# A change to a kernel

A Trainium2 kernel in raw Bass. Each change is traced through the code before it is run; then its result is given, and at the end why.

## The inputs

From the reference program:

~~~python
D_MODEL = 1024
BATCH = 1
SEQ = 512
DEPTH = 1
PLE_DIM = 256
D_MIX = D_MODEL
W_GRP = D_MIX // 4
N_HEADS_GRP = 4
HEAD_DIM = W_GRP // N_HEADS_GRP
GMLP_CHUNK = 128
RGLRU_CONV = 4
RGLRU_C = 8.0
HGRN_CHUNK = 64
POOL_WINDOWS = (2, 4, 8, 16)
D_FF = 2816
FFN_CONV = 3
EPS = 1e-6
COLS_A = 2 * W_GRP
COLS_B = 2 * W_GRP
COLS_C = 4 * W_GRP
COLS_D = W_GRP
OFF_B = COLS_A
OFF_C = OFF_B + COLS_B
OFF_D = OFF_C + COLS_C
D_PROJ = OFF_D + COLS_D
DEPTH_2 = 2
HEAD_DIM_2 = 64
ATTN_Q_HEADS = 8
ATTN_KV_HEADS = 2
ATTN_GROUP = ATTN_Q_HEADS // ATTN_KV_HEADS
ATTN_WIDTH = ATTN_Q_HEADS * HEAD_DIM_2
ATTN_KV_WIDTH = ATTN_KV_HEADS * HEAD_DIM_2
WINDOW = 128
ATTN_BLOCK = 128
RWKV_HEADS = 8
RWKV_WIDTH = RWKV_HEADS * HEAD_DIM_2
DECAY_LORA = 64
ICLR_LORA = 64
GATE_LORA = 128
RWKV_SIZES = (RWKV_WIDTH, RWKV_WIDTH, RWKV_WIDTH, DECAY_LORA, ICLR_LORA, GATE_LORA)
RWKV_COLS = sum(RWKV_SIZES)
RWKV_LN_EPS = 64e-5
RET_HEADS = 8
RET_WIDTH = RET_HEADS * HEAD_DIM_2
RET_CHUNK = 128
def setup_inputs(seed=0):
    out = dict(first_inputs(seed))
    for name, value in second_inputs(seed + 1).items():
        if name != "x":
            out[name + "_2"] = value
    return out
def setup_inputs(seed=0):
    import zlib
    import numpy as np
    out = dict(_drawn_inputs(seed))
    spreads = {}
    factors = {'a_ln_g': 8.0,
     'a_ln_b': 7.787,
     'b_ba': 8.0,
     'b_bx': 8.0,
     'c_norm_g': 5.286,
     'norm2_g': 2.71,
     'norm3_g': 26.327,
     'attn_q_norm_g_2': 8.0,
     'attn_k_norm_g_2': 8.0,
     'attn_sinks_2': 147.906,
     'rwkv_w2_2': 8.0,
     'rwkv_a0_2': 3.614,
     'rwkv_k_k_2': 7.183,
     'rwkv_k_a_2': 5.912,
     'rwkv_lnx_g_2': 6.065,
     'rwkv_lnx_b_2': 5.984,
     'norm2_g_2': 2.706}
    for name, (base, spread) in spreads.items():
        noise = np.random.default_rng([zlib.crc32(name.encode()), seed]).standard_normal(out[name].shape)
        drawn = base * np.exp(spread * noise) if base else spread * noise
        out[name] = jnp.asarray(drawn.astype(out[name].dtype))
    for name, factor in factors.items():
        out[name] = (out[name] * factor).astype(out[name].dtype)
    return out
~~~

## The kernel

This version passes the check below. Parts that the changes do not touch are left out, as marked.

~~~python
from contextlib import ExitStack
import numpy as np
import concourse.bass as bass
from concourse import mybir
F32, F32R, U32 = mybir.dt.float32, mybir.dt.float32r, mybir.dt.uint32
ACT, ALU = mybir.ActivationFunctionType, mybir.AluOpType
AX = mybir.AxisListType
P = 128
T = 512
NT = T // P
D = 1024
DC = D // P
LAYERS = 2
HD = 64
CH = 64
FFC = 2816 // P
# ... lines 17 to 20 left out
B1_IN, X_OUT, O_PAIRS, PE_PAIRS = 9, 4, 24, 8
# ... lines 22 to 28 left out
U_CW, U_CB, U_BA, U_BX, U_LAM, U_CN, U_DS, U_FW, U_FB = 0, 8, 10, 12, 14, 16, 18, 20, 20 + 3 * 2 * FFC
U_N = U_FB + 2 * FFC
def shape_constants():
# ... lines 32 to 53 left out
    row, col = (i % CH)[:, None], np.arange(CH)[None, :]
# ... lines 55 to 58 left out
    lev = [(i[:, None] // (2 * m) == i[None, :] // (2 * m)) & (i[:, None] % (2 * m) < m) & (i[None, :] % (2 * m) >= m)
           for m in (1, 2, 4, 8, 16, 32, 64)]
# ... lines 61 to 80 left out
def build(nc, dram, out):
    ctx = ExitStack()
    with ctx:
        at = [16512]
# ... lines 85 to 106 left out
        y_hi, _ = place("y_hi", (DC, T), F32R)
        y_lo, _ = place("y_lo", (DC, T), F32R)
        m1 = {}
# ... lines 110 to 113 left out
        def states(n):
            return z[:, 8 + n // 2, (n % 2) * 2 * P:(n % 2 + 1) * 2 * P]
        att, _ = place("att", (2, 2, 4, P))
        sml, _ = place("sml", (64,))
        assert at[0] <= 229376, at[0]
        at[0] = base
# ... lines 120 to 122 left out
        at[0] = base
        for name, shape in RETAT:
            K[name], _ = place(name, shape)
        at[0] = max(end, at[0])
# ... lines 127 to 153 left out
        at[0] = scratch
# ... lines 155 to 162 left out
        at[0] = mixer
# ... lines 164 to 169 left out
        at[0] = mixer
# ... lines 171 to 174 left out
        at[0] = max(end_rt, at[0])
        an["k"], _ = place("an_k", (2, P + T))
        assert at[0] <= 229376, at[0]
        at[0] = mixer
# ... lines 179 to 182 left out
        bank = [ctx.enter_context(nc.psum_tensor(f"bank{s}", [P, T], F32)) for s in range(6)]
# ... lines 184 to 194 left out
        y_ready, x_in, squared = sem("y_ready"), [sem(f"x_in{c}") for c in range(DC)], sem("squared")
# ... lines 196 to 199 left out
        s1 = {n: sem("b1_" + n) for n in (
            "z", "vT", "iev", "act1", "vn", "wm", "sv", "conv", "ri", "sig", "la", "ea", "mlt", "scan", "hx", "rh", "hl", "qs", "lv",
            "ex", "qk", "sc", "scev", "sca", "free", "ed", "edx", "kh", "qe", "khT", "khv", "o", "kv", "st", "on", "os", "osq", "pool", "dwy", "sqr",
            "gel", "sil")}
# ... lines 204 to 277 left out
        def _(pool):
# ... lines 279 to 328 left out
            top, low, both = slice(0, HD), slice(HD, P), slice(0, P)
# ... lines 330 to 354 left out
            split_pair((4, 4), B1_IN + 3)
            split(X_OUT, (4, 4), B1_IN + X_OUT)
            I = ffn_split(B1_IN + 2 * X_OUT)
            split(PE_PAIRS, (DC, 2), I)
            with pool.Fori(0, LAYERS) as l:
# ... lines 360 to 362 left out
                for j in range(4):
                    high_part(0, I + 2 * j + 1, DC * P)
                    for lev in range(1, 6):
                        if lev == 3:
                            low_part(0, I + 2 * j + 1, DC * P)
                        elif lev == 4:
                            high_part(1, I + 2 * j + 1, DC * P)
                        elif lev == 5:
                            low_part(1, I + 2 * j + 1, DC * P)
                        if lev == 1:
                            pool.wait_ge(s2["scev"], l * 16 + 4 * j + 2)
                        elif lev > 2:
# ... lines 375 to 392 left out
        def _(pe):
# ... lines 394 to 398 left out
            def slot(s, I, a, chunks, early=False):
                hi, lo = a
                if early:
                    pe.wait_ge(w_half[s], I + 1)
                else:
                    pe.wait_ge(w_split[s], I + 2)
                pe.wait_ge(acc_free[s], I + 1)
                pe.sem_inc(pe_turn, 1)
                n = len(chunks)
                for m, v in ((0, hi), (0, lo), (1, hi)):
                    w = (w_hi, w_lo)[m]
                    if early and m == 1:
                        pe.wait_ge(w_split[s], I + 2)
                        pe.sem_inc(pe_turn, 1)
                    for k, c in enumerate(chunks):
                        last = mm(acc[s][:], w[:, s, k * P:(k + 1) * P], v[:, c, :], v is hi and m == 0 and k == 0, m == 1 and k == n - 1)
                    if v is lo:
                        last.then_inc(hi_done[s], 1)
                last.then_inc(slot_done[s], 1)
            def late(s, I, a, chunks, ready, count, order=None):
# ... lines 419 to 422 left out
                for i, k in enumerate(order or range(n)):
                    w, c = slice(k * P, (k + 1) * P), chunks[k]
                    pe.wait_ge(ready, count + i + 1)
# ... lines 426 to 431 left out
            def normed(pairs, I, count, stat):
                late(0, I, xg, full, xg_ready, count)
                stats(stat)
                slot(1, I, xg, full)
                slots(pairs - 1, I + 1, xg, full)
# ... lines 437 to 441 left out
            def hid_slots(I, n, count, ahead=0):
                if not ahead:
                    late(0, I, hid, range(n), hid_ready, count)
                    slot(1, I, hid, range(n))
                else:
                    pe.wait_ge(w_split[0], I + 2)
                    pe.wait_ge(acc_free[0], I + 1)
                    for k in range(n - 1):
                        pe.wait_ge(hid_ready, count + k + 1)
# ... lines 451 to 455 left out
                    pe.wait_ge(hid_ready, count + n)
# ... lines 457 to 464 left out
            def slots(pairs, I0, a, chunks):
                with pe.Fori(0, pairs) as i:
                    for s in range(2):
                        slot(s, I0 + i, a, chunks)
            xg, hid, yy, em = (xg_hi, xg_lo), (hid_hi, hid_lo), (y_hi, y_lo), (emb_hi, emb_lo)
            y1, y2, four = (y1_hi, y1_lo), (y2_hi, y2_lo), range(4)
            full = range(DC)
            def stats(count):
                pe.wait_ge(sumsq_ready, count)
                pe.sem_inc(pe_turn, 1)
                mm(bank[5][:], K["ones"][:], sumsq[:], True, True).then_inc(stat_ready, 1)
            def feed_forward(I, hid0, xg0, stat, ahead=0):
                for k, n in enumerate(PARTS):
                    if k == 0:
                        normed(n, I, xg0, stat)
                    else:
                        slots(n, I, xg, full)
# ... lines 482 to 487 left out
            late(0, 0, xg, full, xg_ready, 0)
            stats(1)
            slot(1, 0, xg, full)
            def pair(i):
                for s in range(2):
                    slot(s, i, xg, full)
# ... lines 494 to 503 left out
            for k, name in enumerate(("wa", "wx")):
                for j in range(2):
                    last = mm(bank[2 + 2 * k + j][:], K[name][:, j, :], m1["ta"][:, j, :], True, True)
            last.then_inc(s1["ri"], 1)
            pair(3)
            slot(0, 4, xg, full)
            pe.wait_ge(s1["z"], 4)
            transposed(0, m1["tg"])
            slot(1, 4, xg, full)
# ... lines 513 to 515 left out
            vtok = z[:, 14:16, :].rearrange("p a b -> p (a b)").rearrange("p (n c) -> p n c", n=NT)
            for j in range(2):
                for n in range(NT):
                    for p in range(2):
                        h = 2 * j + p
                        last = mm(bank[j][p * HD:(p + 1) * HD, n * P:(n + 1) * P], vtok[:, n, h * HD:(h + 1) * HD],
# ... lines 522 to 534 stand in the diff
                        pe.wait_ge(s1["gel"], 1)
                    for tile in range(2):
                        for j in range(2):
                            for p in range(2):
                                sl = slice((2 * half + tile) * P, (2 * half + tile + 1) * P)
                                r = slice(p * HD, (p + 1) * HD)
                                kk, qq = (m1[("tc", "th")[lev % 2]], m1[("tb", "tg")[lev % 2]]) if lev < 7 else (m1["te"], z[:, 6:8, :])
                                last = mm(bank[2 * (count % 2) + p][:, (2 * tile + j) * P:(2 * tile + j + 1) * P],
                                          kk[r, j, sl], qq[r, j, sl], True, True)
                    last.then_inc(s1["sc"], 1)
                    count += 1
                if lev == 0:
# ... lines 547 to 554 stand in the diff
                    for n in range(NT - 1):
                        for j in range(2):
                            o = bank[4 + n // 2][:, (2 * (n % 2) + j) * P:(2 * (n % 2) + j + 1) * P]
                            last = nc.tensor.transpose(o, z[:, 8 + j, n * P:(n + 1) * P], K["ident"][:])
                    last.then_inc(s1["khT"], 1)
                if lev == KV_LEV:
                    pe.wait_ge(s1["khv"], 1)
                    for n in range(NT - 1):
                        for j in range(2):
# ... lines 564 to 582 stand in the diff
                        h = 2 * j + p
                        last = mm(bank[4 + j][p * HD:(p + 1) * HD, n * P:(n + 1) * P], itok[:, n, h * HD:(h + 1) * HD],
                                  att[:, n // 2, p, 2 * (n % 2) + j, :], False, True, True)
                last.then_inc(s1["os"], 1)
            pe.wait_ge(s1["pool"], 1)
# ... lines 588 to 594 stand in the diff
            slot(1, B1_IN + 3, yy, four)
            rest = range(4, DC)
            late(0, B1_IN + X_OUT, yy, rest, y_ready, 4, (2, 3, 0, 1))
            slot(1, B1_IN + X_OUT, yy, rest)
            slots(X_OUT - 1, B1_IN + X_OUT + 1, yy, rest)
            I = feed_forward(B1_IN + 2 * X_OUT, 0, DC, 2, 10)
            late(0, I, xg, full, xg_ready, 2 * DC)
            stats(3)
            slot(1, I, em, range(2))
            with pe.Fori(1, PE_PAIRS) as i:
                slot(0, I + i, xg, full, early=True)
                slot(1, I + i, em, range(2), early=True)
            stats(4)
            with pe.Fori(0, LAYERS) as l:
# ... lines 609 to 628 left out
                both = [(0, 0), (1, 1), (0, 1), (1, 0)]
# ... lines 630 to 633 left out
                def col(n):
                    return slice(n * CH, (n + 1) * CH)
# ... lines 636 to 640 left out
                def sums(j, k):
# ... lines 642 to 644 left out
                    to, frm, at = bank[k // 2], rw[("sq", "bon")[k // 2]], slice(k % 2 * 2 * P, (k % 2 + 1) * 2 * P)
                    last = head_sums(to[:, at], frm[:, at])
# ... lines 647 to 652 left out
                def rwkv_pair(j):
# ... lines 654 to 677 left out
                    for n in range(NT):
                        for p, c in both:
# ... lines 680 to 685 left out
                    for n in range(NT):
                        for p, c in both:
# ... lines 688 to 696 left out
                    for lev in range(1, 6):
# ... lines 698 to 703 left out
                        for n in range(NT):
                            for p, c in corners:
                                last = mm(bank[1 + p][other(p, c), col(n)], rw["TL"][half[c], lev % 2, p, n, :], X[half[c], p, n, :], True, True)
                        last.then_inc(s2["y"], 2)
                        if lev == 2:
                            fill(3)
                            after("scev", j, 4, 4)
                            for n in range(NT):
                                for p, c in corners:
                                    last = mm(bank[(5, 0)[p]][other(p, c), col(n)],
                                              SCK[half[c], p, n, 0, :], rw["tokV"][half[c], n, half[p]], True, True)
                            last.then_inc(s2["w"], 1)
                        elif lev == 3 and j < 3:
# ... lines 717 to 723 left out
                        for n in range(NT):
                            for p, c in corners:
                                h = other(p, c)
                                last = mm(bank[3 + p][half[c], col(n)], Y[h, p, n, :], G[h, p, n, :], True, True)
# ... lines 728 to 739 left out
                    for n in range(NT):
                        for p, c in both:
# ... lines 742 to 744 left out
                    for n in range(NT):
                        for p, c in both:
                            mm(bank[2 + c][half[p], col(n)], SCB[half[c], p, n, 2, :], AU[half[c], p, n, 1, :], n == 0, False, True)
                    for n in range(NT):
                        for p, c in both:
                            last = mm(bank[2 + c][half[p], col(n)], rw["tokK"][half[c], n, half[p]], rw["tokV"][half[c], n, half[p]],
                                      False, True, True)
                    last.then_inc(s2["dd"], 1)
                    for n in range(NT):
                        for p, c in both:
                            mm(bank[4 + c][half[p], col(n)], AU[half[c], p, n, 1, :], SCB[half[c], p, n, 1, :], n == 0, False, True)
                    for n in range(NT):
                        for p, c in both:
                            last = mm(bank[4 + c][half[p], col(n)], rw["tokV"][half[c], n, half[p]], SCK[half[c], p, n, 1, :],
# ... lines 759 to 855 left out
                for n in range(NT):
# ... lines 857 to 891 left out
                    slot(0, F + 1, xg, full)
# ... lines 893 to 900 left out
                    slot(1, F + 1, y1, four)
                I = O + 2 * NT
                for n in range(NT):
                    F = I + 2 * n
                    slot(0, F, xg, full)
# ... lines 906 to 908 left out
                    slot(1, F, y2, four)
                    slot(0, F + 1, xg, full)
# ... lines 911 to 917 left out
                    slot(1, F + 1, y2, four)
# ... lines 919 to 931 left out
                slot(0, I, xg, full)
                pe.wait_ge(s4["done"], l * NT + NT)
                pe.sem_inc(pe_turn, 1)
                slot(1, I, y1, four)
                with pe.Fori(1, DC) as j:
                    slot(0, I + j, xg, full)
                    slot(1, I + j, y1, four)
# ... lines 939 to 943 left out
        def _(dve):
# ... lines 945 to 947 left out
            def tt(o, a, b, op=ALU.mult):
                return v.tensor_tensor(o, a, b, op)
            def done(s, I):
                dve.wait_ge(slot_done[s], I + 2)
            def splitted(hi, lo, src):
                v.tensor_copy(hi, src)
                dve.drain()
                return tt(lo, src, bits(hi), ALU.subtract)
# ... lines 956 to 985 left out
            def hidden(j, gate, val, h=None):
# ... lines 987 to 989 left out
                splitted(hid_hi[:, j, :], hid_lo[:, j, :], h).then_inc(hid_ready, 1)
# ... lines 991 to 1019 left out
            ms(m1["td"][:])
            ms(att[:])
            dve.wait_ge(first_in, load_wait * len(FIRST))
            def take(i, s, dst):
                scaled(s, i, dst[:, s, :]).then_inc(acc_free[s], 1)
                if s == 1:
                    dve.drain()
                    dve.sem_inc(s1["z"], 1)
            for s in range(2):
                take(0, s, z[:, 2:4, :])
# ... lines 1030 to 1032 left out
            def col(k):
                return vec[:, k:k + 1]
            for j in range(2):
                v.tensor_copy(m1["td"][:, j, 16:], z[:, 2 + j, :])
            dve.drain()
            for j in range(2):
                v.tensor_scalar(m1["ta"][:, j, :], m1["td"][:, j, 16:16 + T], col(U_CW + 4 * j + 3), col(U_CB + j), ALU.mult, ALU.add)
            dve.drain()
            for k in range(3):
                for j in range(2):
                    v.scalar_tensor_tensor(m1["ta"][:, j, :], m1["td"][:, j, 13 + k:13 + k + T], col(U_CW + 4 * j + k),
                                           m1["ta"][:, j, :], ALU.mult, ALU.add)
                dve.drain()
                if k == 0:
                    take(1, 0, z[:, 4:6, :])
            dve.sem_inc(s1["conv"], 1)
            lam, lp = vec[:, U_LAM:U_LAM + 2], [sml[:, 8 + 2 * k:10 + 2 * k] for k in range(8)]
            v.tensor_scalar(lp[0], lam, -1.0, 0.0, ALU.mult, ALU.max)
            v.tensor_scalar(lp[1], lam, -1.0, None, ALU.mult)
            dve.drain()
            tt(lp[1], lp[1], lam, ALU.min)
            dve.drain()
# ... lines 1055 to 1060 stand in the diff
            v.reciprocal(lp[3], lp[3])
            dve.drain()
            tt(lp[3], lp[3], lp[2])
            dve.drain()
            tt(lp[4], lp[3], lp[3])
# ... lines 1066 to 1069 left out
                dve.drain()
                v.tensor_scalar(lp[5], lp[5], 1.0 / k, None, ALU.add)
                dve.drain()
            tt(lp[5], lp[5], lp[3])
            dve.drain()
# ... lines 1075 to 1083 stand in the diff
            tt(m1["ta"][:], m1["ta"][:], z[:, 16:18, :])
            dve.drain()
            dve.sem_inc(s1["mlt"], 1)
            take(3, 0, m1["tg"])
            dve.wait_ge(s1["sil"], 1)
            v.scalar_tensor_tensor(m1["th"][:], zf, 0.0, m1["tf"][:], ALU.min, ALU.subtract)
            take(3, 1, m1["tg"])
            lf = m1["td"][:, :, 0:T]
            for j in range(2):
                v.tensor_tensor_scan(lf[:, j, :], K["reset128"][:], m1["th"][:, j, :], 0.0, ALU.mult, ALU.add)
            dve.drain()
            dve.sem_inc(s1["free"], 1)
            def decays(lev):
                m, e = 1 << lev, m1[("tf", "ta")[lev % 2]]
# ... lines 1098 to 1102 left out
            def decayed(lev):
                m, e, k = 1 << lev, m1[("tf", "ta")[lev % 2]], lev % 2
                for second, dst, src in ((1, ("tb", "tg")[k], z[:, 6:8, :]), (0, ("tc", "th")[k], m1["te"][:])):
# ... lines 1106 to 1110 left out
            def chosen(lev):
                for half in range(2):
# ... lines 1113 to 1116 left out
                    dve.sem_inc(s1["scev"], 1)
            def added(tiles):
# ... lines 1119 to 1122 left out
                for n in tiles:
                    for j in range(2):
                        for p in range(2):
                            r, c = slice(p * HD, (p + 1) * HD), slice(j * P + p * HD, j * P + (p + 1) * HD)
                            new = bank[4 + n // 2][r, (n % 2) * 2 * P + c.start:(n % 2) * 2 * P + c.stop]
                            if n == 0:
                                v.tensor_copy(states(n)[r, c], new)
                            else:
                                v.scalar_tensor_tensor(states(n)[r, c], states(n - 1)[r, c], sml[r, 56 + 4 * j + n:57 + 4 * j + n], new,
# ... lines 1132 to 1139 stand in the diff
            take(4, 0, z[:, 0:2, :])
            dve.wait_ge(s1["scan"], 1)
            tt(m1["tb"][:], m1["tb"][:], z[:, 16:18, :])
            dve.drain()
            dve.sem_inc(s1["hx"], 1)
            dve.wait_ge(s1["act1"], 2)
            st = sml[:, 24:48].rearrange("p (n c) -> p n c", n=NT)
            ag = sml[:, 48:56].rearrange("p (n c) -> p n c", n=NT)
# ... lines 1148 to 1154 left out
            take(4, 1, z[:, 0:2, :])
            dve.wait_ge(s1["sqr"], 1)
            for n in range(NT):
                v.tensor_scalar(vtok[:, n, :], vtok[:, n, :], ag[:, n, 0:1], sml[:, n:n + 1], ALU.subtract, ALU.mult)
# ... lines 1159 to 1164 left out
            take(5, 0, z[:, 6:8, :])
            dve.wait_ge(s1["rh"], 1)
            tt(m1["ta"][:], m1["ta"][:], m1["tb"][:])
            dve.drain()
            for j in range(2):
                v.tensor_tensor_scan(m1["tb"][:, j, :], m1["tc"][:, j, :], m1["ta"][:, j, :], 0.0, ALU.mult, ALU.add)
# ... lines 1171 to 1180 stand in the diff
                tt(r3(m1["tg"][:, j, :], NT), r3(bank[j][:], NT), mid(K["bs"][:, j, :], NT), ALU.add)
            dve.drain()
# ... lines 1183 to 1189 stand in the diff
                if lev == 1:
# ... lines 1191 to 1238 stand in the diff
            add_to_x(B1_IN + X_OUT, DC)
            norm_end(2)
            I, pre = B1_IN + 2 * X_OUT, 0
            fw = vec[:, U_FW:U_FW + 6 * FFC].rearrange("p (i s k) -> p i s k", s=2, k=3)
            fb = vec[:, U_FB:U_FB + 2 * FFC].rearrange("p (i s) -> p i s", s=2)
            for k, n in enumerate(PARTS):
                if k == 1:
                    dve.wait_ge(first_in, load_wait * (len(FIRST) + 1))
                    for j in range(2):
                        splitted(emb_hi[:, j, :], emb_lo[:, j, :], emb[:, j, :])
# ... lines 1249 to 1285 left out
            def squares(j, count):
                dve.wait_ge(hi_ready, 3 * DC + count)
                tt(sumsq[:], sumsq[:], bank[2 + j % 2][:], ALU.add)
                tt(sumsq_fin, sumsq_fin, bank[4 - 4 * (j % 2)][:], ALU.add)
            def low_half(c, count):
                dve.wait_ge(hi_ready, 3 * DC + count)
# ... lines 1292 to 1315 left out
            with dve.Fori(0, LAYERS) as l:
# ... lines 1317 to 1340 left out
                def decays(j, step):
# ... lines 1342 to 1347 left out
                    elif step == 2:
# ... lines 1349 to 1351 left out
                    elif step == 4:
# ... lines 1353 to 1356 left out
                    elif step == 5:
                        v.scalar_tensor_tensor(kp, kp, 1.0, zk, ALU.add, ALU.mult)
                        dve.drain()
                    elif step == 6:
# ... lines 1361 to 1376 left out
                def low(j):
# ... lines 1378 to 1397 left out
                def rwkv_pair(j):
                    F = I + 2 * j
                    def take(s, k):
                        scaled(s, F + k, z_rt[:, 4 * j + 2 * k + s, :]).then_inc(acc_free[s], 1)
                    def key_scores(p):
                        tt(rw["SCK"][:, p].rearrange("p n s t -> p n (s t)"), r3(bank[(5, 0)[p]][:], NT), mid(K["rwmask"][:], NT))
                        say("scev")
# ... lines 1405 to 1465 left out
                    v.tensor_copy(rw["S"][:, 1, :], bank[2][:, 0:HD])
# ... lines 1467 to 1476 left out
                        v.scalar_tensor_tensor(rw["S"][:, i + 1, :], rw["S"][:, i, :], rw["pc"][:, n, c:c + 1],
                                               bank[2 + c][:, n * HD:(n + 1) * HD], ALU.mult, ALU.add)
# ... lines 1479 to 1647 left out
                with dve.Fori(0, DC) as j:
# ... lines 1649 to 1652 left out
                    splitted(hid_hi[:, j, :], hid_lo[:, j, :], ffn["h"][:]).then_inc(hid_ready, 1)
# ... lines 1654 to 1662 left out
        def _(act):
            def fn(o, i, f, **kw):
                return nc.scalar.activation(o, i, f, **kw)
            def rsqrt(o, sums, n, eps=None):
                if eps is None:
                    fn(o, sums, ACT.Ln)
                else:
                    fn(o, sums, ACT.Ln, scale=1.0 / n, bias=K["eps"][:, eps:eps + 1])
                act.drain()
                return fn(o, o, ACT.Exp, scale=-0.5)
            LOG_EXP, EXP_TANH, SIGMOID, SILU, GELU, SQRT = (
                "natural_log_exp_and_others", "exp_and_others", "sigmoid_and_others", "silu_and_others",
                "gelu_apprx_tanh_and_others", "sqrt_and_others")
            def table(name):
                nc.scalar.preload_act_table_set(name)
            def roots(count, load=True):
                if load:
                    table(LOG_EXP)
                act.wait_ge(stat_ready, count)
                act.sem_inc(act_turn, 1)
                rsqrt(rstd[:], bank[5][:], D, 0).then_inc(root_ready, 1)
            def high_halves(added, gain):
                table(LOG_EXP)
                for j in range(DC):
# ... lines 1687 to 1689 left out
                    fn(bank[j % 2][:], x[:, j, :], ACT.Identity, scale=g)
                    fn(xg_hi[:, j, :], x[:, j, :], ACT.Identity, scale=g)
                    fn(bank[2 + j % 2][:], x[:, j, :], ACT.Square).then_inc(hi_ready, 1)
            def gates(n, pre0, f, name, src="t"):
                table(name)
# ... lines 1695 to 1698 left out
            table(LOG_EXP)
            act.wait_ge(keep_in, load_wait * (len(KEEP) - 1))
            for c in range(DC):
# ... lines 1702 to 1704 left out
                fn(xg_hi[:, c, :], x[:, c, :], ACT.Identity, scale=K["gains"][:, G_N1, c:c + 1])
                fn(bank[c % 4][:], x[:, c, :], ACT.Square).then_inc(hi_ready, 1)
# ... lines 1707 to 1710 left out
            lp = [sml[:, 8 + 2 * k:10 + 2 * k] for k in range(8)]
            act.wait_ge(s1["la"], 1)
            fn(lp[2], lp[1], ACT.Exp).then_inc(s1["ea"], 1)
            table(GELU)
            act.wait_ge(s1["z"], 2)
            fn(z[:, 4:6, :], z[:, 4:6, :], ACT.Gelu_apprx_tanh).then_inc(s1["act1"], 1)
            table(SIGMOID)
            act.wait_ge(s1["ri"], 1)
            for j in range(2):
                fn(z[:, 2 + j, :], bank[2 + j][:], ACT.Sigmoid, bias=vec[:, U_BA + j:U_BA + j + 1])
            for j in range(2):
                last = fn(z[:, 16 + j, :], bank[4 + j][:], ACT.Sigmoid, bias=vec[:, U_BX + j:U_BX + j + 1])
            last.then_inc(s1["sig"], 1)
            act.wait_ge(s1["z"], 3)
            fn(m1["te"][:], z[:, 8:10, :], ACT.Sigmoid, scale=-1.0)
            table(LOG_EXP)
            fn(m1["tf"][:], z[:, 8:10, :], ACT.Abs)
            act.drain()
            fn(m1["tf"][:], m1["tf"][:], ACT.Exp, scale=-1.0)
            act.drain()
            fn(m1["tf"][:], m1["tf"][:], ACT.Ln, bias=1.0).then_inc(s1["sil"], 1)
            table(EXP_TANH)
            act.wait_ge(s1["mlt"], 1)
            fn(m1["tc"][:], z[:, 2:4, :], ACT.Exp, scale=-1.0)
            fn(m1["tb"][:], z[:, 2:4, :], ACT.Tanh)
            table(LOG_EXP)
            act.drain()
            inv = z[:, 16:18, :]
            fn(inv, m1["tb"][:], ACT.Ln, bias=1.0)
            act.drain()
            fn(inv, inv, ACT.Exp, scale=-1.0).then_inc(s1["scan"], 1)
            def decay(lev):
                act.wait_ge(s1["ex"], lev + 1)
                e = m1[("tf", "ta")[lev % 2]]
                fn(e[:], e[:], ACT.Abs)
                act.drain()
                fn(e[:], e[:], ACT.Exp, scale=-1.0).then_inc(s1["hl"], 1)
            decay(0)
            table(GELU)
# ... lines 1750 to 1753 left out
            table(LOG_EXP)
            act.wait_ge(s1["lv"], 1)
            ag = sml[:, 48:56].rearrange("p (n c) -> p n c", n=NT)
            rsqrt(sml[:, 0:4], ag[:, :, 1], 1, 0).then_inc(s1["sqr"], 1)
            table(SQRT)
            act.wait_ge(s1["hx"], 1)
            fn(m1["tb"][:], m1["tb"][:], ACT.Sqrt, scale=2.0).then_inc(s1["rh"], 1)
            table(GELU)
            act.wait_ge(s1["z"], 5)
            fn(z[:, 0:2, :], z[:, 0:2, :], ACT.Gelu_apprx_tanh).then_inc(s1["act1"], 1)
            table(SILU)
            act.wait_ge(s1["z"], 6)
            fn(z[:, 6:8, :], z[:, 6:8, :], ACT.Silu).then_inc(s1["qs"], 1)
            table(LOG_EXP)
            decay(1)
            decay(2)
            act.wait_ge(s1["vT"], 2)
            for b in range(2):
                last = fn(z[:, 16 + b, :], bank[4 + b][:], ACT.Copy)
            last.then_inc(s1["iev"], 1)
            decay(3)
            decay(4)
            act.wait_ge(s1["ed"], 1)
            fn(z[:, 8:10, :], z[:, 8:10, :], ACT.Exp)
            fn(z[:, 14:16, :], m1["td"][:, :, 0:T], ACT.Exp)
# ... lines 1779 to 1796 stand in the diff
                    for p in range(2):
# ... lines 1798 to 1809 stand in the diff
            high_halves(DC, G_N3)
            roots(3, False)
            table(SIGMOID)
            def finished(j):
                act.wait_ge(x_ready, 2 * DC + j + 1)
                fn(bank[2 + j % 2][:], x[:, j, :], ACT.Square)
                fn(bank[4 - 4 * (j % 2)][:], x[:, j, :], ACT.Square, scale=K["gains"][:, G_FIN, j:j + 1])
                fn(x[:, j, :], x[:, j, :], ACT.Identity, scale=K["gains"][:, G_FIN, j:j + 1]).then_inc(hi_ready, 1)
            def high_half(c):
                fn(xg_hi[:, c, :], x[:, c, :], ACT.Identity, scale=K["gains"][:, G_L, c:c + 1]).then_inc(hi_ready, 1)
# ... lines 1820 to 1834 left out
            with act.Fori(0, LAYERS) as l:
                roots(2 * l + 5)
                table(SIGMOID)
# ... lines 1838 to 1847 left out
                def sigmoids(j):
                    after("wa", j, 1, 1)
                    fn(rw["eM"][:], bank[0][:], ACT.Sigmoid, bias=vcol(V_W0 + j))
                    fn(rw["a"][:], bank[5][:], ACT.Sigmoid, bias=vcol(V_A0 + j)).then_inc(s2["sig"], 1)
                def keys(j):
                    fn(rw["kk"][:], z_rw[:, 4 + j, :], ACT.Identity, scale=vcol(V_KK + j))
                    fn(rw["sq"][:], z_rw[:, 4 + j, :], ACT.Square, scale=vcol(V_KK + j)).then_inc(s2["kks"], 1)
                def exponentials(j):
                    after("L", j, 1, 1)
                    fn(rw["AR"][:, :, 0, :], r3(rw["eM"][:], NT), ACT.Exp, scale=-DECAY)
                    act.drain()
                    fn(rw["eM"][:], rw["Lr"][:], ACT.Exp, scale=DECAY)
                def to_end(j):
                    for i in range(8):
                        at = slice(i * CH, (i + 1) * CH)
                        fn(rw["Dl"][:, at], rw["Lr"][:, at], ACT.Exp, scale=DECAY, bias=rw["end"][:, i:i + 1])
                def swapped(p, src):
                    G = rw["G"][:, p].rearrange("p n t -> p (n t)")
                    if p == 0:
                        last = fn(G, src, ACT.Copy)
                    else:
                        for c in range(2):
                            last = fn(G[(1 - c) * HD:(2 - c) * HD, :], src[c * HD:(c + 1) * HD, :], ACT.Copy)
                    last.then_inc(s2["gev"], 1)
                def read_out(j):
                    after("yo", j, 1, 1)
                    y = z_rw[:, 4 + j, :].rearrange("p (n c t) -> p n c t", n=NT, c=2)
                    for c in range(2):
                        fn(y[:, :, c, :], r3(bank[4 + c][:, 0:T // 2], NT), ACT.Copy)
                def spread(j):
                    act.drain()
                    fn(rw["Lr"][:], z_rw[:, 4 + j, :], ACT.Square).then_inc(s2["ysq"], 1)
                    after("yvar", j, 1, 1)
                    rsqrt(rw["Lr"][:], bank[3][:], HD, 1).then_inc(s2["yroot"], 1)
                def rwkv_pair(j):
                    if j > 0:
                        read_out(j - 1)
                    fn(rw["AR"][:, :, 1, :], r3(rw["Lr"][:], NT), ACT.Exp, scale=-DECAY).then_inc(s2["exp"], 1)
# ... lines 1886 to 1890 left out
                    fn(rw["tokV"][:].rearrange("p n e -> p (n e)"), bank[0][:], ACT.Copy)
                    fn(rw["tokK"][:].rearrange("p n e -> p (n e)"), bank[5][:], ACT.Copy).then_inc(s2["tok"], 1)
                    after("tr", j, 2, 2)
                    fn(rw["AW"][:, :, 0, 0, :], r3(bank[2][:], NT)[:, :, 0:HD], ACT.Copy)
                    for c in range(2):
                        fn(rw["AW"][(1 - c) * HD:(2 - c) * HD, :, 1, 0, :], r3(bank[2][c * HD:(c + 1) * HD, :], NT)[:, :, HD:P], ACT.Copy)
                    for p in range(2):
                        last = fn(rw["SCB"][:, p, :, 2, :], r3(bank[1][:], NT)[:, :, p * HD:(p + 1) * HD], ACT.Copy)
# ... lines 1899 to 1901 left out
                    if j < 3:
                        table(SIGMOID)
                    for lev in range(1, 6):
# ... lines 1905 to 1912 left out
                        if lev == 2:
                            after("w", j, 1, 1)
                            for p in range(2):
                                last = fn(rw["AW"][:, :, p, 1, :], r3(bank[(5, 0)[p]][:, 0:T // 2], NT), ACT.Copy)
                            last.then_inc(s2["wev"], 1)
                        elif lev == 3 and j < 3:
                            table(LOG_EXP)
                    after("au", j, 1, 1)
                    fn(rw["AU"][:, 0].rearrange("p n s t -> p (n s t)"), bank[0][:], ACT.Copy).then_inc(s2["auev"], 1)
                    after("tq", j, 1, 1)
                    for c in range(2):
                        last = fn(rw["T"][:, :, c, :], r3(bank[c][:], NT)[:, :, HD:P], ACT.Copy)
# ... lines 1925 to 1933 left out
                table(LOG_EXP)
# ... lines 1935 to 1944 left out
                def root_of(count, pairs):
                    act.wait_ge(s4["ss"], AT_PAIRS * l + count)
                    act.sem_inc(act_turn, 1)
                    for o, b in pairs:
                        fn(o, bank[b][:], ACT.Ln, scale=1.0 / HD, bias=K["eps"][:, 0:1])
                    act.drain()
                    for o, b in pairs:
                        last = fn(o, o, ACT.Exp, scale=-0.5)
# ... lines 1953 to 1956 left out
                fn(z_at[:, 5, :], bank[5][:], ACT.Copy).then_inc(s4["root"], 1)
                table(SILU)
# ... lines 1959 to 1963 left out
                for n in range(NT):
                    after(s3, "vT", n)
                    fn(rt["vt"][:], bank[5][:], ACT.Copy).then_inc(s3["vt"], 1)
                    if n > 0:
                        after(s3, "done", n - 1)
                    fn(rt["gs"][:], tile_of(z_rt, 8, 4, n), ACT.Silu).then_inc(s3["silu"], 1)
                    table(SIGMOID)
                    gate_sigmoid(2 * n)
                    table(LOG_EXP)
                    after(s3, "osum", n)
                    rsqrt(rt["sq"][:], r3(bank[4][:], 4), HD, 0).then_inc(s3["root"], 1)
                    table(SIGMOID)
                    after(s4, "kn", n)
                    for kv in range(2):
                        r, q, at_n = slice(kv * HD, (kv + 1) * HD), slice((1 - kv) * HD, (2 - kv) * HD), slice(n * P + P, n * P + 2 * P)
                        last = fn(an["k"][q, kv, at_n], an["k"][r, kv, at_n], ACT.Copy)
# ... lines 1980 to 2034 left out
def lay_out(a):
# ... lines 2036 to 2047 left out
    both = [c for j in range(FFC) for c in (j, FFC + j)]
    def ffn(name, up, down):
        pairs, at = slots(up, both), 0
# ... lines 2051 to 2070 left out
    for l in range(LAYERS):
        w = {k[:-2]: v[l] for k, v in a.items() if k.endswith("_2")}
        s = slots(w["w_in"]).reshape(-1, P, DC * P)
        def take(order):
            return s[np.asarray(order)].reshape(-1, 2, P, DC * P)
# ... lines 2076 to 2083 left out
        pairs, at = np.stack([gate, up], 1), 0
# ... lines 2085 to 2111 left out
~~~

## The check

Each version is built for the chip and then run in the instruction-level simulator with its race detector on. The run must end, and the outputs must be finite and agree with the reference within bounds. A version can fail by a data race, a semaphore race, a deadlock, NaN or inf, wrong values, a read of memory that it has not written, or a refusal by the build. The simulator fills memory that was never written with NaN and refuses most reads of bytes that still belong to an earlier tile.

## Change 1, to the kernel above

~~~diff
--- before.py
+++ after.py
@@ -522,13 +522,14 @@
                                   K["ws"][:, h, :], True, True)
             last.then_inc(s1["sv"], 1)
             pair(6)
+            slot(0, 7, xg, full)
             itok = z[:, 16:18, :].rearrange("p (s t) c -> p s (t c)", s=1)[:, 0, :].rearrange("p (n c) -> p n c", n=NT)
             count = 0
             for lev in range(8):
                 pe.wait_ge(s1["qk"], lev + 1)
                 for half in range(2):
-                    if count >= 12:
-                        pe.wait_ge(s1["sca"], count - 11)
+                    if count >= 10:
+                        pe.wait_ge(s1["sca"], count - 9)
                     elif count >= 2:
                         pe.wait_ge(s1["scev"], count - 1)
                     elif count == 0:
@@ -547,8 +548,8 @@
                     pe.wait_ge(s1["z"], 7)
                     pe.wait_ge(s1["sig"], 1)
                     transposed(4, m1["th"])
-                if lev < 4:
-                    slot(lev % 2, 7 + lev // 2, xg, full)
+                if lev < 3:
+                    slot((lev + 1) % 2, 7 + (lev + 1) // 2, xg, full)
                 if lev == KH_LEV:
                     pe.wait_ge(s1["kh"], 1)
                     pe.wait_ge(s1["iev"], 1)
@@ -564,19 +565,18 @@
                             last = mm(bank[4 + n // 2][:, (2 * (n % 2) + j) * P:(2 * (n % 2) + j + 1) * P], states(n)[:, j * P:(j + 1) * P],
                                       itok[:, n, j * P:(j + 1) * P], True, True)
                     last.then_inc(s1["kv"], 1)
-                if 4 <= lev < 7:
-                    if lev == 4:
+                if 3 <= lev < 7:
+                    if lev == 3:
                         pe.wait_ge(y_ready, 4)
-                    for s in range(2):
-                        slot(s, B1_IN + lev - 4, yy, four)
+                    for s in range(2 if lev < 6 else 1):
+                        slot(s, B1_IN + lev - 3, yy, four)
             pe.wait_ge(s1["st"], NT - 1)
             pe.wait_ge(s1["qe"], 1)
             for j in range(2):
                 for n in range(1, NT):
                     sl = slice(n * P, (n + 1) * P)
                     mm(bank[4 + j][:, sl], states(n - 1)[:, j * P:(j + 1) * P], z[:, 14 + j, sl], n == 1, False, True)
-            pe.wait_ge(s1["scev"], 12)
-            pe.wait_ge(s1["sca"], 4)
+            pe.wait_ge(s1["scev"], 10)
             for j in range(2):
                 for n in range(NT):
                     for p in range(2):
@@ -588,7 +588,6 @@
             for j in range(2):
                 last = mm(bank[2 + j][:], K["dw"][:, j, :], z[:, 12 + j, :], True, True)
             last.then_inc(s1["dwy"], 1)
-            slot(0, B1_IN + 3, yy, four)
             for j in range(2):
                 pe.wait_ge(s1["osq"], j + 1)
                 head_sums(bank[j][:], m1["ta"][:, j, :]).then_inc(s1["on"], 1)
@@ -1055,6 +1054,8 @@
             dve.sem_inc(s1["la"], 1)
             take(1, 1, z[:, 4:6, :])
             tt(K["ws"][:], K["ws"][:], mid(K["causal"][:], 4)).then_inc(s1["wm"], 1)
+            zf = z[:, 8:10, :]
+            take(2, 0, zf)
             dve.wait_ge(s1["ea"], 1)
             v.tensor_scalar(lp[3], lp[2], 2.0, None, ALU.add)
             dve.drain()
@@ -1075,9 +1076,7 @@
             v.scalar_tensor_tensor(lp[0], lp[5], 2.0, lp[0], ALU.mult, ALU.add)
             dve.drain()
             v.tensor_scalar(lp[0], lp[0], 8.0, None, ALU.mult)
-            zf = z[:, 8:10, :]
-            for s in range(2):
-                take(2, s, zf)
+            take(2, 1, zf)
             dve.wait_ge(s1["sig"], 1)
             for j in range(2):
                 v.tensor_scalar(z[:, 2 + j, :], z[:, 2 + j, :], lp[0][:, j:j + 1], None, ALU.mult)
@@ -1132,8 +1131,8 @@
                                                        ALU.mult, ALU.add)
                     dve.drain()
                     dve.sem_inc(s1["st"], 1)
-            def partial(i):
-                for s in range(2):
+            def partial(i, both=range(2)):
+                for s in both:
                     done(s, B1_IN + i)
                     tt(x[:, 2 * i + s, :], x[:, 2 * i + s, :], acc[s][:], ALU.add).then_inc(acc_free[s], 1)
             decays(0)
@@ -1171,10 +1170,8 @@
             dve.drain()
             decays(1)
             take(5, 1, z[:, 6:8, :])
-            tt(m1["tb"][:], m1["tb"][:], z[:, 4:6, :])
-            dve.drain()
-            for j in range(2):
-                splitted(y_hi[:, 2 + j, :], y_lo[:, 2 + j, :], m1["tb"][:, j, :])
+            tt(z[:, 4:6, :], m1["tb"][:], z[:, 4:6, :])
+            take(6, 0, m1["th"])
             dve.wait_ge(s1["act1"], 3)
             dve.wait_ge(s1["sv"], 1)
             for j in range(2):
@@ -1183,7 +1180,6 @@
             dve.sem_inc(s1["gel"], 1)
             tt(z[:, 0:2, :], m1["tg"][:], z[:, 0:2, :])
             dve.drain()
-            take(6, 0, m1["th"])
             dve.wait_ge(s1["qs"], 1)
             for lev in range(7):
                 dve.wait_ge(s1["hl"], lev + 1)
@@ -1191,48 +1187,41 @@
                     dve.wait_ge(s1["vT"], 2)
                 decayed(lev)
                 dve.sem_inc(s1["qk"], 2 if lev == 6 else 1)
-                if 0 < lev < 6:
+                if 0 < lev < 5:
                     chosen(lev - 1)
                 if lev == 0:
                     take(6, 1, m1["th"])
-                if lev < 5:
+                if lev < 3:
                     decays(lev + 2)
-                if lev in (1, 2):
-                    j = lev - 1
-                    splitted(y_hi[:, j, :], y_lo[:, j, :], z[:, j, :])
-                    dve.drain()
-                    dve.sem_inc(y_ready, 2)
-                    take(7, j, z[:, 10:12, :])
-                if lev in (3, 4):
-                    take(8, lev - 3, z[:, 12:14, :])
-                if lev == 5:
-                    partial(0)
+                    for j in ((2, 3), (0,), (1,))[lev]:
+                        splitted(y_hi[:, j, :], y_lo[:, j, :], z[:, (0, 1, 4, 5)[j], :])
+                        dve.drain()
+                        dve.sem_inc(y_ready, 1)
+                if lev < 2:
+                    take(7, lev, z[:, 10:12, :])
+                elif lev < 4:
+                    take(8, lev - 2, z[:, 12:14, :])
+                elif lev < 6:
+                    partial(lev - 4)
             added(range(NT - 1))
-            partial(1)
             partial(2)
-            dve.wait_ge(s1["sca"], 4)
+            partial(3, range(1))
+            dve.wait_ge(s1["sca"], 6)
             chosen(7)
             for j in range(2):
-                dve.wait_ge(s1["os"], j + 1)
-                v.tensor_copy(m1["tb"][:, j, :], bank[4 + j][:])
-                dve.drain()
-                tt(m1["ta"][:, j, :], m1["tb"][:, j, :], m1["tb"][:, j, :])
-                dve.drain()
-                dve.sem_inc(s1["osq"], 1)
+                dve.wait_ge(s1["osq"], j + 1)
+                v.scalar_tensor_tensor(m1["tb"][:, j, :], bank[4 + j][:], col(U_CN + j), z[:, 10 + j, :], ALU.mult, ALU.mult)
             dve.wait_ge(s1["dwy"], 1)
             for j in range(2):
                 v.tensor_scalar(m1["tg"][:, j, :], bank[2 + j][:], col(U_DS + j), None, ALU.mult)
             dve.drain()
             for j in range(2):
                 splitted(y_hi[:, 6 + j, :], y_lo[:, 6 + j, :], m1["tg"][:, j, :]).then_inc(y_ready, 1)
-            partial(3)
-            dve.wait_ge(s1["o"], 1)
-            tt(m1["tb"][:], m1["tb"][:], m1["ta"][:])
-            dve.drain()
+            partial(3, range(1, 2))
             for j in range(2):
-                v.scalar_tensor_tensor(m1["tb"][:, j, :], m1["tb"][:, j, :], col(U_CN + j), z[:, 10 + j, :], ALU.mult, ALU.mult)
-            dve.drain()
-            for j in range(2):
+                dve.wait_ge(s1["o"], j + 1)
+                tt(m1["tb"][:, j, :], m1["tb"][:, j, :], m1["ta"][:, j, :])
+                dve.drain()
                 splitted(y_hi[:, 4 + j, :], y_lo[:, 4 + j, :], m1["tb"][:, j, :]).then_inc(y_ready, 1)
             dve.drain()
             ms(ffn["pad"][:, :, 0:2])
@@ -1779,18 +1768,23 @@
             for j in range(2):
                 last = fn(sml[:, 56 + 4 * j:60 + 4 * j], r3(m1["td"][:, j, 0:T], NT)[:, :, P - 1], ACT.Exp)
             last.then_inc(s1["edx"], 1)
-            decay(5)
-            decay(6)
-            act.wait_ge(s1["khT"], 1)
-            for n in range(NT - 1):
-                last = fn(states(n), bank[4 + n // 2][:, (n % 2) * 2 * P:(n % 2 + 1) * 2 * P], ACT.Copy)
-            last.then_inc(s1["khv"], 1)
-            table(SILU)
-            act.wait_ge(s1["z"], 8)
-            fn(z[:, 10:12, :], z[:, 10:12, :], ACT.Silu)
-            for lev in (5, 6):
-                if lev == 5:
-                    act.wait_ge(s1["scev"], 10)
+            for lev, at in ((5, 8), (6, 24)):
+                m = 1 << lev
+                k = T // (2 * m)
+                low = [sml[:, at + k * j:at + k * (j + 1)] for j in range(2)]
+                mids = [m1["td"][:, j, 0:T].rearrange("p (b m) -> p b m", m=2 * m)[:, :, m - 1] for j in range(2)]
+                for j in range(2):
+                    fn(low[j], mids[j], ACT.Copy, scale=-1.0)
+                act.drain()
+                act.wait_ge(s1["qk"], lev - 1)
+                e = m1[("tf", "ta")[lev % 2]]
+                for j in range(2):
+                    for b in range(k):
+                        t0 = 2 * m * b
+                        fn(e[:, j, t0:t0 + m], m1["td"][:, j, t0:t0 + m], ACT.Exp, scale=-1.0, bias=m1["td"][:, j, t0 + m - 1:t0 + m])
+                        last = fn(e[:, j, t0 + m:t0 + 2 * m], m1["td"][:, j, t0 + m:t0 + 2 * m], ACT.Exp, bias=low[j][:, b:b + 1])
+                last.then_inc(s1["hl"], 1)
+            def corners_of(lev):
                 m = 1 << lev
                 for half in range(2):
                     act.wait_ge(s1["sc"], 2 * lev + half + 1)
@@ -1798,12 +1792,26 @@
                         for r in range(0, P, 2 * m):
                             last = fn(att[r:r + m, half, p, :, r + m:r + 2 * m], r3(bank[2 * half + p][r:r + m, :], 4)[:, :, r + m:r + 2 * m], ACT.Copy)
                     last.then_inc(s1["sca"], 1)
+            act.wait_ge(s1["scev"], 8)
+            corners_of(4)
+            act.wait_ge(s1["khT"], 1)
+            for n in range(NT - 1):
+                last = fn(states(n), bank[4 + n // 2][:, (n % 2) * 2 * P:(n % 2 + 1) * 2 * P], ACT.Copy)
+            last.then_inc(s1["khv"], 1)
+            corners_of(5)
+            table(SILU)
+            act.wait_ge(s1["z"], 8)
+            fn(z[:, 10:12, :], z[:, 10:12, :], ACT.Silu)
+            corners_of(6)
             table(LOG_EXP)
+            for j in range(2):
+                act.wait_ge(s1["os"], j + 1)
+                fn(m1["ta"][:, j, :], bank[4 + j][:], ACT.Square).then_inc(s1["osq"], 1)
             for j in range(2):
                 act.wait_ge(s1["on"], j + 1)
                 fn(m1["ta"][:, j, :], bank[j][:], ACT.Ln, scale=1.0 / HD, bias=K["eps"][:, 0:1])
-            act.drain()
-            fn(m1["ta"][:], m1["ta"][:], ACT.Exp, scale=-0.5).then_inc(s1["o"], 1)
+                act.drain()
+                fn(m1["ta"][:, j, :], m1["ta"][:, j, :], ACT.Exp, scale=-0.5).then_inc(s1["o"], 1)
             high_halves(0, G_N2)
             roots(2, False)
             gates(FFC, 0, ACT.Gelu_apprx_tanh, GELU, "cv")
~~~

### Trace

1. Hunks in diff order.
 - PE: `slot(0, 7, ...)` moves ahead of the level loop; the reuse wait on banks 0-3 becomes `sca >= count - 9` from count 10.
 - PE: levels 0-2 run slots (1,7), (0,8), (1,8).
 - PE: levels 3-6 run the `yy` slots, level 6 only s=0; the final waits become `scev >= 10`, and the later `slot(0, B1_IN + 3)` goes.
 - DVE: `take(2, 0, zf)` moves earlier; `partial` gets a slot argument.
 - DVE: the `tb * z[4:6]` product goes into `z[4:6]`; `take(6, 0)` moves up; the level loop is rescheduled, with `chosen` for 0-3 and 7 and `decays` up to 4.
 - DVE tail: the square moves to ACT and the product with `col(U_CN)` comes earlier; `o` is counted per j.
 - ACT: levels 5 and 6 compute exponentials directly from `td`, with `sml[8:32]`; `corners_of(4..6)` writes `att`; Square goes to `ta`.

2. Slot order. Before: (0,6),(1,6),(0,7),(1,7),(0,8),(1,8), then B1_IN+0..3. After: (0,7) first, lev 0 gives `slot(1, 7)`, lev 1 `slot(0, 8)`, lev 2 `slot(1, 8)`, lev 3 to 5 give pairs 9, 10, 11, lev 6 gives (0,12), and `slot(1, B1_IN + 3)` stays below. The sequence is identical, so the weight splits line up.

3. Bank reuse. Count c writes banks 2*(c%2) and +1, so c-2 must be evacuated. Counts 2..9 wait `scev` 1..8; `chosen(0..3)` supplies eight. Count 10 waits `sca >= 1`, the evacuation of count 8 (level 4, half 0); count 15 waits `sca >= 6`, that of count 13. `chosen(7)` raises `scev` to 10, the final wait. The dropped `sca` wait is covered by count 15 and by DVE's own `sca` 6.

4. Does anything still hold `decayed(6)` off `tb`/`tc` until PE has read level 4? `chosen(4)` in iteration 5 used to. Now iteration 5 calls `partial(1)`, whose `done(s, B1_IN + 1)` needs slots PE issues at level 4 after that level's scores. The Trainium skill's TensorE page has matmuls start and end in program order, so slot completion covers the scores. `decayed(5)` on `tg`/`th` follows `chosen(3)`, which waits for level 3 scores. Closed.

5. Exponential buffers. ACT level 5 writes `ta` after `qk >= 4`, so `decayed(3)`, its last reader, is past. Level 6 writes `tf` after `qk >= 5`, past `decayed(4)`. `ex` reaches 5: `decays(0)`, `decays(1)`, and 2, 3, 4 from iterations 0-2; ACT's remaining printed `decay` calls need at most 5. `hl` gets one increment per level from the last ACTIVATE of a strict FIFO, making 6 and 7 as DVE expects.

6. Values for level 5: m=32, k=8. First half: exp(-lf[t] + lf[t0+31]); lf decreases, so the argument is at most 0. Second half: exp(lf[t] - lf[t0+31]) through `low`. This is exp(-|difference|). Level 6: m=64, k=4, blocks of 128 match `reset128`. The product of the halves is exp(lf[t]-lf[s]) with any shared midpoint. The affine is one fma, so cancellation costs nothing extra.

7. `sml` slots: level 5 uses 8:16 and 16:24, level 6 uses 24:28 and 28:32. Earlier owners are `lp` (8:24) and `st` (24:48), both consumed on DVE before `decays(4)`; ACT passed `ex >= 5`. `edx` sits at 56 and up. `act.drain()` stands between writing and using `low`. The bias operands are [P,1] columns. Exp is in the LOG_EXP set; Copy is filler in every set. `Copy` with `scale=-1.0` is a new combination; the skill's ScalarE page gives scaling as part of ACTIVATE and lists multiplying by a constant for the engine.

8. `corners_of(4)`: m=16, rows start at 0, 32, 64, 96; columns r+16:r+32. That is exactly the `lev` mask for m=16. ACT waits `scev >= 8`, so DVE has finished `chosen(3)`, and DVE writes `att` again only after `sca >= 6`. ACT reads the bank pair of one half while PE writes the other. Closed.

9. Deadlock search over DVE iterations.
 - Before the loop: `take(6, 0)` needs slot (0,6), after the `sv` matmuls, whose DVE inputs precede it in what is printed; slot (0,7) then needs only that take.
 - Iteration 0: `take(7, 0)` has slot (0,7). Iteration 1: `take(7, 1)` has slot (1,7) at PE level 0, after `z >= 7` from `take(6, 1)`.
 - Iteration 2: `take(8, 0)` has slot (0,8) at level 1, needing `scev` 2 from `chosen(0)`. Iteration 3: `take(8, 1)` has slot (1,8) at level 2.
 - `y_ready` reaches 2, 3, 4 in iterations 0, 1, 2, before PE level 3 needs 4.
 - Iteration 4: `partial(0)` has level 3 slots; iteration 5: `partial(1)` has level 4 slots.
 - PE level 6: slot (0,12) needs `partial(2)` after `added`, which depends on `kv`; the KV block stands before the slots in a level, and the old code already needed `partial(1)` after `added` at level 6, so KV_LEV is at most 6.

10. Can `khv` arrive too late? ACT now performs `corners_of(4)` first, needing `sc` 9 and 10. With KV_LEV 4, 5 or 6 those scores precede PE's `khv` wait. With KV_LEV 3 it would lock. At level 6, count 12 needs `sca` 3, hence `khT` by level 5; the old count 12 needed `sca` 1, also behind `khT`, so KH_LEV is at most 5. KH_LEV and KV_LEV are defined in lines left out, so a value of 3 or less for KV_LEV is not excluded by print.

11. In-place `z[4:6]`: `act1` was waited for earlier; the drains before the loop separate the write from the split in iteration 0. Index tuple (0,1,4,5)[2], [3] gives z4, z5 for `y` chunks 2, 3. `th` for `take(6, 0)`: its scan reader is drained long before. `take(2, 0)` writes fresh `z[8]` after `take(1, 0)` freed the accumulator; `take(2, 1)` still drains before `lp[0]` is used.

12. Tail. ACT squares bank 4+j after `os` j+1 and increments `osq`; DVE reads that bank only after `osq`, so ACT and DVE never share it. PE may read `ta[j]` for `head_sums` at the same count. ACT overwrites `ta[j]` with Ln only after `on` j+1. The DVE product reads one PSUM operand; `z[10:12]` Silu precedes Square in the ACT queue. `tb` was last read by PE level 6 scores, before `sca` 6. `o` now reaches 2 and DVE waits j+1; `tb` is drained before use. `y_ready` order 6, 7, 4, 5 matches (2, 3, 0, 1).

13. PE slot (1,12) comes after `head_sums`, which need only ACT's `osq`; `partial(3, range(1, 2))` waits for it without holding anything PE needs. Slot (0,13) needs `partial(3)[0]`, issued earlier. Closed.

14. Forecast. The riskiest new access is `decayed(6)` over `tb`/`tc`, closed by `done(s, B1_IN + i)` in `partial(1)`. Left over are the unseen KV_LEV and any unseen Pool wait on `ex` or unseen use of `td`. No printed line gives a fault, so a pass is forecast.

Verdict before the run: it passes the check (chance of passing: 83 in 100).

### Result

The version passed the check.

## Why change 1 passed

A near version failed with a data race:

~~~text
PsumBankConflict: PSUM bank conflict (core 0): Activation READ(bank4) and the earlier DVE READ(bank4) both use PSUM bank 6, partitions 0-31, and nothing orders them: the earlier instruction is DVE instruction #178 and engine Activation is only synchronized with DVE instructions through #177.
[cut]
~~~

From that version to this one:

~~~diff
--- before.py
+++ after.py
@@ -1210,5 +1210,5 @@
             chosen(7)
             for j in range(2):
-                dve.wait_ge(s1["os"], j + 1)
+                dve.wait_ge(s1["osq"], j + 1)
                 v.scalar_tensor_tensor(m1["tb"][:, j, :], bank[4 + j][:], col(U_CN + j), z[:, 10 + j, :], ALU.mult, ALU.mult)
             dve.wait_ge(s1["dwy"], 1)
~~~

The change makes both engines read `bank[4 + j]` at the tail. ACT runs `fn(m1["ta"][:, j, :], bank[4 + j][:], ACT.Square).then_inc(s1["osq"], 1)` after `os` reaches j+1, and DVE multiplies the same bank by `col(U_CN + j)` and `z[:, 10 + j, :]`. The line that keeps them apart is `dve.wait_ge(s1["osq"], j + 1)`: the increment rides on the Square, so DVE starts on a bank only when ACT's read is complete. `os` could not do this, because PE raises it and both engines would be released by the same increment.

The near version had `os` in that wait. Its message reports an Activation read and a DVE read of tensor bank4, in PSUM bank 6, with ACT ordered only through DVE #177 while the DVE read is #178. The pair is the j = 0 Square and product: `bank4` is the name of `bank[4]`, and the version that passed differs only in the wait before that product.

The deciding rule is in the message and also on the Trainium skill's PSUM page: two engines must not use one bank and quadrant together, reads against reads included. The page adds that colliding reads mostly return wrong data.

Before the change the tail had one reader of this result: DVE copied `bank[4 + j]` to `tb` and squared that copy.

On a chip. No chip run of this version is shown, and a pass in the simulator leaves that open.

The trace in hindsight. The forecast was right. Step 12 decided the point that the near version exposes: "DVE reads that bank only after osq", so the two reads cannot overlap. Steps 3, 4 and 9 close the bank reuse, the overwriting of `tb`/`tc` and the new slot schedule; the recount agrees, with `scev` ending at 10 and `sca` at 6. Step 10 rested on left-out constants: with `KV_LEV` at 3 PE would wait for `khv` while ACT waits for `sc` 9, so the completed run rules that out. Step 14 rested on the same unseen value and on unseen Pool waits or uses of `td`; the simulator run met no failure there. Step 14 named `decayed(6)` as riskiest, though the shared bank read was the closer call.

To carry over. When work on a PSUM bank is split between ACT and DVE and one PE increment releases both, check that the second reader is ordered after the first reader's own instruction, as here by a semaphore which that instruction raises, and not only after the PE increment, even if both accesses only read.
